# A change to a kernel

A Trainium2 kernel in Tile. Each change is traced through the code before it is run; then its result is given, and at the end why.

## The inputs

From the reference program:

~~~python
D_MODEL = 1024
BATCH = 1
SEQ = 256
DEPTH = 2
N_A_LAYERS = DEPTH // 2
N_B_LAYERS = DEPTH - N_A_LAYERS
DN_ALPHA = (2.0 * DEPTH) ** 0.25
DN_BETA = (8.0 * DEPTH) ** -0.25
LN_EPS = 1e-5
HEAD_NORM_EPS = 1e-6
MIX_WIDTH = D_MODEL
MEM_LEN = 256
MEM_HEADS = 4
MEM_HEAD_DIM = D_MODEL // 16
MEM_WIDTH = MEM_HEADS * MEM_HEAD_DIM
GLA_HEADS = 4
GLA_DV = (MIX_WIDTH - MEM_WIDTH) // GLA_HEADS
GLA_DK = GLA_DV // 2
GLA_GATE_RANK = 16
GLA_TAU = 16.0
GLA_CHUNK = 64
GLA_QK_WIDTH = GLA_HEADS * GLA_DK
GLA_V_WIDTH = GLA_HEADS * GLA_DV
DIL_PAIRS = ((128, 1), (512, 4), (2048, 16))
DIL_GROUPS = len(DIL_PAIRS)
DIL_SLOTS = 6
DIL_HEAD_DIM = (MIX_WIDTH - MEM_WIDTH) // DIL_SLOTS
DIL_BLOCK = 128
DIL_Q_WIDTH = DIL_GROUPS * DIL_SLOTS * DIL_HEAD_DIM
DIL_KV_WIDTH = DIL_SLOTS * DIL_HEAD_DIM
PEER_N_KEYS = 128
PEER_EXPERTS = PEER_N_KEYS * PEER_N_KEYS
PEER_HEADS = 8
PEER_TOPK = 16
PEER_QDIM = 256
PEER_HALF = PEER_QDIM // 2
PEER_TOKEN_BLOCK = 128
A_IN_WIDTH = A_M1
def setup_inputs(seed: int = 0) -> dict:
    key = jax.random.key(seed)
    ks = jax.random.split(key, 20)
    n = jax.random.normal
    D = D_MODEL
    return {
        'x': n(ks[0], (BATCH, SEQ, D), jnp.float32),
        'mem': n(ks[1], (BATCH, MEM_LEN, D), jnp.float32),
        'a_w_in': n(ks[2], (N_A_LAYERS, D, A_IN_WIDTH), jnp.float32) * D ** -0.5,
        'a_w_gate2': n(ks[3], (N_A_LAYERS, GLA_GATE_RANK, GLA_QK_WIDTH), jnp.float32) * GLA_GATE_RANK ** -0.5,
        'a_b_gate': 0.02 * n(ks[4], (N_A_LAYERS, GLA_QK_WIDTH), jnp.float32),
        'a_norm_g': 1.0 + 0.02 * n(ks[5], (N_A_LAYERS, GLA_V_WIDTH), jnp.float32),
        'b_w_in': n(ks[6], (N_B_LAYERS, D, B_IN_WIDTH), jnp.float32) * D ** -0.5,
        'shared_w_kv': n(ks[7], (D, 2 * DIL_KV_WIDTH), jnp.float32) * D ** -0.5,
        'w_mem_kv': n(ks[8], (DEPTH, D, 2 * MEM_WIDTH), jnp.float32) * D ** -0.5,
        'w_out': n(ks[9], (DEPTH, MIX_WIDTH, D), jnp.float32) * (MIX_WIDTH ** -0.5 * DN_BETA),
        'ln_mix_g': 1.0 + 0.02 * n(ks[10], (DEPTH, D), jnp.float32),
        'ln_mix_b': 0.02 * n(ks[11], (DEPTH, D), jnp.float32),
        'ln_ffn_g': 1.0 + 0.02 * n(ks[12], (DEPTH, D), jnp.float32),
        'ln_ffn_b': 0.02 * n(ks[13], (DEPTH, D), jnp.float32),
        'peer_w_q': n(ks[14], (DEPTH, D, PEER_HEADS * PEER_QDIM), jnp.float32) * D ** -0.5,
        'peer_sub_keys': n(ks[15], (DEPTH, 2, PEER_N_KEYS, PEER_HALF), jnp.float32) * PEER_HALF ** -0.5,
        'peer_u': n(ks[16], (DEPTH, PEER_EXPERTS, D), jnp.float32) * D ** -0.5,
        'peer_v': n(ks[17], (DEPTH, PEER_EXPERTS, D), jnp.float32) * (DN_BETA * PEER_HEADS ** -0.5),
    }
def setup_inputs(seed=0):
    import zlib
    import numpy as np
    out = dict(_drawn_inputs(seed))
    spreads = {}
    factors = {'a_b_gate': 8.0, 'a_norm_g': 22.514, 'mem': 2.753}
    for name, (base, spread) in spreads.items():
        noise = np.random.default_rng([zlib.crc32(name.encode()), seed]).standard_normal(out[name].shape)
        drawn = base * np.exp(spread * noise) if base else spread * noise
        out[name] = jnp.asarray(drawn.astype(out[name].dtype))
    for name, factor in factors.items():
        out[name] = (out[name] * factor).astype(out[name].dtype)
    return out
~~~

## The kernel

This version passes the check below. Parts that the changes do not touch are left out, as marked.

~~~python
import math
from contextlib import ExitStack
import concourse.bass as bass
import concourse.tile as tile
from concourse import mybir
from concourse.masks import make_identity
from concourse._compat import with_exitstack
F32 = mybir.dt.float32
F32R = mybir.dt.float32r
F16 = mybir.dt.float16
I32 = mybir.dt.int32
U32 = mybir.dt.uint32
AF = mybir.ActivationFunctionType
ALU = mybir.AluOpType
AX = mybir.AxisListType
PSUM = bass.MemoryType.PSUM
P = 128
D = 1024
T = 256
NT = 2
NC = 8
ALPHA = 4.0 ** 0.25
LN_EPS = 1e-5
HEAD_EPS = 1e-6
G_HEADS, G_DK, G_DV, G_RANK, G_CHUNK = 4, 96, 192, 16, 64
A_Q, A_K, A_V, A_R, A_G, A_M = 0, 384, 768, 1536, 2304, 2320
SLOTS = 6
HEADS, TOPK, KEYS = 8, 16, 128
CH = 32
RAW, SPL = 3, 4
LOAD, SPLIT = 2, 3
LATE = 3
MS, GA, DE = 1, 1, 4
BETW = 2
ABUF = 3
GSC = 2048.0
SLICE = 64
GHW = (1.14, 0.6, 0.6, 0.6)
class Trunk:
    def __init__(self, ctx, tc, args, out):
        self.ctx, self.tc, self.nc = ctx, tc, tc.nc
        self.a, self.out = args, out
        self.ev = []
        self.nw2 = self.nsplit = 0
        self.cons = ctx.enter_context(tc.tile_pool(name="cons", bufs=1))
        self.st = ctx.enter_context(tc.tile_pool(name="st", bufs=2))
        self.ps = ctx.enter_context(tc.tile_pool(name="ps", bufs=4, space=PSUM))
        self.dr = ctx.enter_context(tc.tile_pool(name="dr", bufs=1, space=bass.MemoryType.DRAM))
        self.pa = ctx.enter_context(tc.tile_pool(name="pa", bufs=1, space=PSUM))
    def do(self, f, *a):
        self.ev.append(("do", f, a, False, 0.0))
    def fill(self, weight, f, *a):
        self.ev.append(("do", f, a, True, weight))
    def free(self, k):
        self.ev.append(("free", k))
    def block(self, kind, src, use, part=0):
        self.ev.append(("blk", kind, src, use, part))
    def take(self):
        e, self.ev = self.ev, []
        return e
    @staticmethod
    def merge(main, side):
        whole = sum(e[4] for e in side)
        res, k, got = [], 0, 0.0
        for i, e in enumerate(main):
            res.append(e)
            while k < len(side) and got + side[k][4] / 2 <= (i + 1) * whole / len(main):
                got += side[k][4]
                res.append(side[k])
                k += 1
        return res + side[k:]
    @staticmethod
    def weave(main, plan):
        res, n = [], -1
        for e in main:
            res.append(e)
            if e[0] == "blk":
                n += 1
                for at, steps in plan:
                    if at == n:
                        res += steps
        return res
    def step(self, f, *a):
        return [("do", f, a, False, 0.0)]
    def drive(self, ev):
# ... lines 86 to 92 left out
        at = loaded = split = 0
        def load(upto):
            nonlocal loaded
            while loaded < min(len(loads), upto):
                raw[loaded] = self.load(loads[loaded][1], loads[loaded][2])
                loaded += 1
# ... lines 99 to 104 left out
        def splits(upto):
            nonlocal split
            while split < min(len(blocks), upto, caps[0] if caps else upto):
                load(unit[split] + 1)
                done[split] = self.split(*blocks[split][1:3], raw[unit[split]], blocks[split][4])
                split += 1
        self.ahead = lambda: load(RAW)
        post, later = None, None
        for e in ev:
# ... lines 114 to 132 left out
            post = e[3](*done.pop(at))
            at += 1
        while post or later:
            if later:
                later()
            later, post = (post() if post else None), None
    def load(self, kind, src):
        nc = self.nc
        r = self.st.tile([P, 2 * D], F32, name="raw", tag="raw", bufs=RAW)
        if kind[0] == "u":
            for i in range(4):
                nc.sync.dma_start(out=r[32 * i:32 * i + 32].rearrange("p (j c) -> p j c", c=256),
                                  in_=src[:, 256 * i:256 * i + 256].rearrange("(j p) c -> p j c", p=32))
            return r
        if kind in ("v", "vd"):
            n = src.shape[0] // P
            nc.sync.dma_start(out=r[:, :D * n].rearrange("p (b d) -> p b d", d=D),
                              in_=src.rearrange("(b p) d -> p b d", p=P))
            return r
        if kind == "vp":
            for i in range(4):
                nc.sync.dma_start(
                    out=r[32 * i:32 * i + 32].rearrange("p (c n) -> p c n", c=NC),
                    in_=src[256 * i:256 * i + 256].rearrange("(c q) n -> q c n", q=32))
            return r
        n = src.shape[1]
        r = r[:, :NC * n]
        nc.sync.dma_start(out=r.rearrange("p (c n) -> p c n", n=n), in_=src.rearrange("(c p) n -> p c n", p=P))
        return r
    def split(self, kind, src, r, part):
        nc = self.nc
        cols = kind in ("vp", "vq", "vc")
        if cols:
            n = src.shape[1] // (1 if kind == "vc" else 2)
            r = r.rearrange("p (c n) -> p c n", c=NC)[:, :, n * part:n * part + n]
        else:
            r = r[:, D * part:D * part + D]
        vector = kind[1:] == "d" or self.nsplit < 4
        self.nsplit += 1
        lo = (nc.vector if vector else nc.gpsimd).tensor_tensor
        if kind[0] == "u":
            l = self.st.tile([P, 8, 4, 32], F32R, name="ul", tag="sl", bufs=SPL)
            h = self.st.tile([P, 8, 4, 32], F32R, name="uh", tag="sh", bufs=SPL)
            t = self.st.tile([P, 8, 4, 32], F32, name="ut", tag="ut", bufs=2)
            nc.vector.transpose(t, r.rearrange("p (j c q) -> p c j q", j=4, c=NC))
            nc.scalar.activation(h, t, AF.Copy)
            lo(l, t, h, ALU.subtract)
            return h.rearrange("p c j q -> p c (j q)"), l.rearrange("p c j q -> p c (j q)")
        h = self.st.tile([P, D], F32R, name="vh", tag="sh", bufs=SPL)
        l = self.st.tile([P, D], F32R, name="vl", tag="sl", bufs=SPL)
        if cols:
            h, l = (x[:, :NC * n].rearrange("p (c n) -> p c n", c=NC) for x in (h, l))
        nc.scalar.activation(h, r, AF.Copy)
        lo(l, r, h, ALU.subtract)
        return h, l
    def mm3(self, out, sh, sl, mh, ml, start, stop, skip=False):
        mm = self.nc.tensor.matmul
        mm(out, lhsT=sh, rhs=mh, start=start, stop=False, skip_group_check=skip)
        mm(out, lhsT=sh, rhs=ml, start=False, stop=False, skip_group_check=skip)
        mm(out, lhsT=sl, rhs=mh, start=False, stop=stop, skip_group_check=skip)
    def w(self, shape=None, name="w"):
        return self.ps.tile(shape or [P, 512], F32, name=name, tag="w", bufs=4)
    def w2(self, shape=None, name="w2"):
        if "acc" in self.s:
            return self.w(shape, name)
        self.nw2 = (self.nw2 + 1) % 4
        return self.pa.tile(shape or [P, 512], F32, name=name, tag="acc%d%d" % divmod(self.nw2, 2), bufs=1)
    def proj_t(self, x, src, kind="vc", evac=None, part=0, late=False):
        def use(wh, wl):
            xh, xl = x()
            ps = self.w(name="pt")[:wh.shape[2], :T]
            for c in range(NC):
                self.mm3(ps, wh[:, c], wl[:, c], xh[:, c], xl[:, c], c == 0, c == NC - 1)
            return lambda: evac(ps) if late else (evac(ps), None)[1]
        self.block(kind, src, use, part)
    def proj_n(self, x, src, evac):
        hold = {}
        def use(part, wh, wl):
            xh, xl = x()
            wh = wh.rearrange("p (c n) -> p c n", n=256)
            wl = wl.rearrange("p (c n) -> p c n", n=256)
            for t in range(NT):
                if part == 0:
                    hold[t] = self.w(name="pn")
                for c in range(4):
                    k = 4 * part + c
                    self.mm3(hold[t][:, :256], xh[:, k, P * t:P * t + P], xl[:, k, P * t:P * t + P],
                             wh[:, c], wl[:, c], k == 0, k == NC - 1)
            if part:
                return lambda: ([evac(t, hold[t][:, :256]) for t in range(NT)], None)[1]
        for part in range(2):
            self.block("vn", src, lambda h, l, part=part: use(part, h, l), part)
    def consts(self):
        nc, c = self.nc, self.cons
        self.ident = c.tile([P, P], F32, name="ident")
        make_identity(nc, self.ident)
        self.places = c.tile([P, TOPK, TOPK], F16, name="places")
        nc.gpsimd.iota(self.places, pattern=[[1, TOPK], [0, TOPK]], base=0, channel_multiplier=0,
                       allow_small_or_imprecise_dtypes=True)
        self.eps_ln = c.tile([P, 1], F32, name="eps_ln")
        nc.vector.memset(self.eps_ln, LN_EPS)
        self.eps_hd = c.tile([P, 1], F32, name="eps_hd")
        nc.vector.memset(self.eps_hd, HEAD_EPS)
        self.keysT = c.tile([P, 2, P], F32, name="keysT")
        self.kmT = c.tile([P, 2, T], F32, name="kmT")
        self.vm = c.tile([P, NT, 256], F32, name="vm")
        self.away = self.dr.tile([P, CH, T], F32, name="away")
        self.spill = [self.dr.tile([T, D], F32, name=f"spill{i}") for i in range(3)]
    def root(self, s, v, scale, eps):
        n = v.shape[1]
        self.nc.scalar.activation(s[:, n:2 * n], v, AF.Sqrt, bias=eps, scale=scale)
    def newton(self, out, s, v, scale, eps):
        nc, n = self.nc, v.shape[1]
        ve, t, y = (s[:, n * k:n * k + n] for k in range(3))
        nc.vector.tensor_scalar(ve, v, scale, eps, op0=ALU.mult, op1=ALU.add)
        nc.vector.reciprocal(y, t)
        if n == 1:
            nc.vector.scalar_tensor_tensor(t, y, ve, y, op0=ALU.mult, op1=ALU.mult)
        else:
            nc.vector.tensor_tensor(t, y, y, ALU.mult)
            nc.vector.tensor_tensor(t, t, ve, ALU.mult)
        nc.vector.tensor_scalar(t, t, -0.5, 1.5, op0=ALU.mult, op1=ALU.add)
        nc.vector.tensor_tensor(out, y, t, ALU.mult)
    def pair(self, pool, tag):
        return (pool.tile([P, NC, T], F32R, name=tag + "h", tag=tag + "h", bufs=1),
                pool.tile([P, NC, T], F32R, name=tag + "l", tag=tag + "l", bufs=1))
    def transposed(self, dst, src, t):
        nc = self.nc
        h, l = dst
        ts = slice(P * t, P * t + P)
        for c in range(0, NC, 4):
            ps = self.w2([P, 4, P], name="tp")
            for k in range(4):
                nc.tensor.transpose(ps[:, k], src[:, P * (c + k):P * (c + k + 1)], self.ident)
            nc.scalar.activation(h[:, c:c + 4, ts], ps, AF.Copy)
            nc.vector.tensor_tensor(l[:, c:c + 4, ts], ps, h[:, c:c + 4, ts], ALU.subtract)
    def ln_load(self, g, b, n, tag):
        nc, s = self.nc, self.s
        if n == 0:
            r = s["ln"] = s["x"]
            s["squares"] = s["vv"].rearrange("p t d -> p (t d)")[:, :D]
        else:
            r = s["ln"] = self.pl.tile([P, 7, D], F32, name="rows", tag=tag, bufs=3 if tag == "big" else 1)
            s["squares"] = r[:, 6]
            for t in range(NT):
                nc.sync.dma_start(out=r[:, 2 + t], in_=self.spill[n - 1][P * t:P * t + P])
        nc.sync.dma_start(out=r[:, 0], in_=g.unsqueeze(0).to_broadcast([P, D]))
        nc.sync.dma_start(out=r[:, 1], in_=b.unsqueeze(0).to_broadcast([P, D]))
    def ln_parts(self, n, t):
        v = D if n == 1 else 256 * (2 if t == 0 else 3)
        return slice(0, v), slice(v, D)
    def ln_sums(self, n, t):
# ... lines 285 to 287 left out
        mv = s["mv", t] = self.cons.tile([P, 8], F32, name="mv", tag="mv", bufs=2)
# ... lines 289 to 298 left out
    def ln_side(self, n, t):
        nc, r, nm = self.nc, self.s["ln"], self.s["mv", t][:, 2:3]
        x, y, w = r[:, 2 + t], r[:, 4 + t], self.ln_parts(n, t)[1]
        nc.scalar.activation(y[:, w], x[:, w], AF.Identity, bias=nm)
        nc.gpsimd.tensor_tensor(y[:, w], y[:, w], r[:, 0, w], ALU.mult)
    def ln_root(self, n, t):
        nc, mv = self.nc, self.s["mv", t]
        rs = mv[:, 4:5]
        self.newton(rs, mv[:, 5:8], mv[:, 3:4], 1.0 / D, LN_EPS)
        y, w = self.s["ln"][:, 4 + t], self.ln_parts(n, t)[1]
        if n != 1:
            nc.scalar.activation(y[:, w], y[:, w], AF.Copy, scale=rs)
    def ln_norm(self, n, t):
        nc, s = self.nc, self.s
        r, mv = s["ln"], s.pop(("mv", t))
        x, y, b, rs = r[:, 2 + t], r[:, 4 + t], r[:, 1], mv[:, 4:5]
        v, w = self.ln_parts(n, t)
        if n % 2:
            if n != 1:
                nc.gpsimd.tensor_tensor(x[:, w], y[:, w], b[:, w], ALU.add)
            for p in [slice(0, 512), slice(512, v.stop)] if n == 3 and t else [v]:
                nc.vector.scalar_tensor_tensor(x[:, p], y[:, p], rs, b[:, p], op0=ALU.mult, op1=ALU.add)
            return
        x = x.rearrange("p (c i q) -> p i c q", c=8, q=32)
        for k in range(4):
            yk, bk = (a[:, 256 * k:256 * k + 256].rearrange("p (c q) -> p c q", q=32) for a in (y, b))
            if 256 * k < v.stop:
                nc.vector.scalar_tensor_tensor(x[:, k], yk, rs, bk, op0=ALU.mult, op1=ALU.add)
            else:
                nc.gpsimd.tensor_tensor(x[:, k], yk, bk, ALU.add)
    def ln_turn(self, n, t):
        r = self.s["ln"]
        if t == 0:
            self.xT = self.pair(self.cons, "xT")
        self.transposed(self.xT, r[:, 2 + t], t)
    def ln_out(self, n, t):
        nc, r = self.nc, self.s["ln"]
        y = r[:, 2 + t]
        if n % 2 == 0:
            y = r[:, 4 + t]
            nc.scalar.activation(y.rearrange("p (i c q) -> p c i q", c=8, q=32),
                                 r[:, 2 + t].rearrange("p (c i q) -> p c i q", c=8, q=32), AF.Copy)
        for w in ([slice(0, 512), slice(512, D)] if n == 3 and t else [slice(0, D)]):
            nc.sync.dma_start(out=(self.out[0] if n == 3 else self.spill[n])[P * t:P * t + P, w], in_=y[:, w])
    def finish(self, n, between=None):
        self.do(self.ln_sums, n, 0)
        if n != 1:
            self.do(self.ln_side, n, 0)
        self.do(self.ln_root, n, 0)
        self.do(lambda: [f() for f in self.s.pop("late")])
        self.do(self.ln_sums, n, 1)
        self.do(self.ln_norm, n, 0)
        if n != 1:
            self.do(self.ln_side, n, 1)
        if n == 3:
            self.do(self.ln_out, n, 0)
        self.do(self.ln_root, n, 1)
        self.do(self.ln_norm, n, 1)
        self.do(self.s.pop, "acc")
        if n < 3:
            turns = [("do", self.ln_turn, (n, t), False, 0.0) for t in range(NT)]
            if between:
                head = self.take()
                between()
                self.ev = head + self.weave(self.take(), [(BETW, turns)])
            else:
                self.ev += turns[:1]
                self.free(1)
                self.ev += turns[1:]
                self.free(2)
            self.do(self.ln_out, n, 0)
        self.do(self.ln_out, n, 1)
    def acc(self):
        return [[self.pa.tile([P, 512], F32, name=f"acc{t}{k}", tag=f"acc{t}{k}", bufs=1)
                 for k in range(2)] for t in range(NT)]
    def row_blocks(self, lhs, src, i, n, part=0, kind="v"):
        mm = self.nc.tensor.matmul
        first, last = i == 0, i == n - 1
        def tile(ah, al, vh, vl, t):
            acc = self.s["acc"][t]
            steps = [(a, v, k, st, sp)
                     for a, v, st, sp in ((ah, vh, first, False), (ah, vl, False, False), (al, vh, False, last))
                     for k in range(2)]
            if last:
                steps.sort(key=lambda e: e[2])
            for a, v, k, st, sp in steps:
                mm(acc[k], lhsT=a[:, P * t:P * t + P], rhs=v[:, 512 * k:512 * k + 512], start=st, stop=sp)
        def use(vh, vl):
            ah, al = lhs()
            tile(ah, al, vh, vl, 0)
            if i == n - LATE:
                one = self.cons.tile([P, 1], F32, name="one", tag="one", bufs=1)
                self.nc.scalar.activation(one, self.eps_ln, AF.Sqrt)
            if i < n - LATE:
                tile(ah, al, vh, vl, 1)
            else:
                self.s.setdefault("late", []).append(lambda: tile(ah, al, vh, vl, 1))
        self.block(kind, src, use, part)
    def mem_start(self, x, pair):
        s = self.s
        s["memT"] = pair
        for t in range(NT):
            self.transposed(pair, x[:, t], t)
    def mem_kv(self, l):
        nc, s = self.nc, self.s
        W = self.a["w_mem_kv"][l]
        for j in range(2):
            self.proj_t(lambda: s["memT"], W[:, :256], kind="vq", part=j,
                        evac=lambda ps, j=j: nc.scalar.activation(self.kmT[:, j], ps, AF.Copy))
        self.proj_n(lambda: s["memT"], W[:, 256:512],
                    lambda t, ps: nc.scalar.activation(self.vm[:, t], ps, AF.Copy))
    def mem_q(self, W):
        nc, s = self.nc, self.s
        def evac(j, ps):
            if j == 0:
                s["qmT"] = self.pl.tile([P, 2, T], F32, name="qmT")
            nc.scalar.activation(s["qmT"][:, j], ps, AF.Copy)
        for j in range(2):
            self.proj_t(lambda: self.xT, W, kind="vq", part=j, evac=lambda ps, j=j: evac(j, ps))
    def mem_attn(self, at):
        nc, s = self.nc, self.s
        def softmax(h):
            pl = self.pl
            j, b = divmod(h, 2)
            b *= 64
            sc = self.w2([P, NT, T], name="ms")
            for t in range(NT):
                nc.tensor.matmul(sc[:, t], lhsT=s["qmT"][b:b + 64, j, P * t:P * t + P],
                                 rhs=self.kmT[b:b + 64, j], start=True, stop=True)
            mx = pl.tile([P, 3, NT], F32, name="mmx", tag="mmx", bufs=2)
            nc.vector.tensor_reduce(mx[:, 0], sc, AX.X, ALU.max, negate=True)
            nc.vector.tensor_scalar(mx[:, 0], mx[:, 0], 0.125, None, op0=ALU.mult)
            p = pl.tile([P, NT, T], F32, name="mp", tag="mp", bufs=4)
            for t in range(NT):
# ... lines 433 to 435 left out
            for t in range(NT):
                nc.vector.tensor_scalar(p[:, t], p[:, t], mx[:, 2, t:t + 1], None, op0=ALU.mult)
            s["mp", h] = p
        def turn(h):
            p = s.pop(("mp", h))
            pt = self.w2([P, NT, T], name="mpt")
            for m in range(NT):
                for t in range(NT):
                    nc.tensor.transpose(pt[:, m, P * t:P * t + P], p[:, t, P * m:P * m + P], self.ident)
            pT = s["mpT", h] = self.pl.tile([P, NT, T], F32, name="mpT", tag="mpT", bufs=2)
            nc.scalar.activation(pT, pt, AF.Copy)
        def mix(j):
            po = self.w2(name="mo")
            for h in (2 * j, 2 * j + 1):
                pT = s.pop(("mpT", h))
                b = 64 * (h % 2)
                for m in range(NT):
                    nc.tensor.matmul(po[b:b + 64, :T], lhsT=self.vm[:, m, 64 * h:64 * h + 64], rhs=pT[:, m],
                                     start=m == 0, stop=m == 1)
            self.to_cat(6 + j, po[:, :T])
        return ([(at + h, self.step(softmax, h)) for h in range(4)]
                + [(at + 4, self.step(turn, 0) + self.step(turn, 1)), (at + 5, self.step(mix, 0)),
                   (at + 6, self.step(turn, 2) + self.step(turn, 3)), (at + 7, self.step(mix, 1))])
    def cat(self):
        s = self.s
        if "catT" not in s:
            s["catT"] = self.pair(self.pl, "mcT")
        return s["catT"]
    def to_cat(self, c, src):
        nc = self.nc
        h, l = self.cat()
        nc.scalar.activation(h[:, c], src, AF.Copy)
        nc.vector.tensor_tensor(l[:, c], src, h[:, c], ALU.subtract)
    def keys(self, l):
        nc = self.nc
        sk = self.pl.tile([P, 2, P], F32, name="sk")
        nc.sync.dma_start(out=sk, in_=self.a["peer_sub_keys"][l].rearrange("p n e -> n p e"))
        ps = self.w2([P, 2, P], name="kt")
        for p in range(2):
            nc.tensor.transpose(ps[:, p], sk[:, p], self.ident)
        nc.scalar.activation(self.keysT, ps, AF.Copy)
    def w_out(self, l):
        s, a = self.s, self.a
        def start():
            s["acc"] = self.acc()
            self.ln_load(a["ln_mix_g"][l], a["ln_mix_b"][l], 2 * l, "rows")
        self.do(start)
        for i, c in enumerate((6, 7, 0, 1, 2, 3, 4, 5)):
            self.row_blocks(lambda c=c: (s["catT"][0][:, c], s["catT"][1][:, c]),
                            a["w_out"][l, P * (c - i % 2):P * (c - i % 2) + 2 * P], i, NC, i % 2)
    def layer_a(self):
        nc, s, a = self.nc, self.s, self.a
        W = a["a_w_in"][0]
        xT = lambda: self.xT
        H = G_HEADS
        def start():
            pl = self.pl
            r = s["x"] = pl.tile([P, 6, D], F32, name="rows")
# ... lines 494 to 497 left out
            s["w2"] = pl.tile([G_RANK, 384], F32, name="w2")
            nc.sync.dma_start(out=s["w2"], in_=a["a_w_gate2"][0])
            s["bg"] = pl.tile([1, 384], F32, name="bg")
            nc.sync.dma_start(out=s["bg"], in_=a["a_b_gate"])
            s["one"] = pl.tile([1, P], F32, name="one")
            nc.vector.memset(s["one"], 1.0)
            tri = s["tri"] = pl.tile([P, P], F32, name="tri")
# ... lines 505 to 511 left out
            s["gT"] = pl.tile([G_RANK, T], F32, name="gT")
            s["cum"] = pl.tile([G_DK, H, T], F32, name="cum")
            for n in ("ep", "em", "ee"):
                s[n] = pl.tile([G_DK, H, T], F32, name=n)
            s["ken"] = pl.tile([P, NT, H, G_DK], F32, name="ken")
            s["vv"] = pl.tile([P, NT, 768], F32, name="vv")
            s["rr"] = pl.tile([P, NT, 768], F32, name="rr")
            s["o"] = pl.tile([P, NT, 768], F32, name="o")
            s["at"] = pl.tile([P, NT, H, P], F32, name="at")
            s["S"] = pl.tile([G_DK, H, 3, G_DV], F32, name="S")
            s["L"] = pl.tile([P, NT, 384], F32, name="L")
            s["ng"] = pl.tile([P, 768], F32, name="ng")
        self.do(start)
        def more():
            for t in range(NT):
                nc.sync.dma_start(out=s["x"][:, 4 + t], in_=a["mem"][0, P * t:P * t + P])
        def norm_g():
            nc.sync.dma_start(out=s["ng"], in_=a["a_norm_g"][0].unsqueeze(0).to_broadcast([P, 768]))
        self.proj_t(xT, W[:, A_G:A_G + G_RANK], evac=lambda ps: nc.scalar.activation(s["gT"], ps, AF.Copy))
        def gate():
            e = self.pl.tile([P, NT, 384], F32, name="lse")
            ps = [self.w2(name="gp")[:, :384] for t in range(NT)]
            for t in range(NT):
                nc.tensor.matmul(ps[t], lhsT=s["gT"][:, P * t:P * t + P], rhs=s["w2"], start=True, stop=False)
                nc.tensor.matmul(ps[t], lhsT=s["one"], rhs=s["bg"], start=False, stop=True)
                nc.scalar.activation(e[:, t], ps[t], AF.Abs)
            nc.scalar.activation(e, e, AF.Exp, scale=-1.0)
            nc.scalar.activation(e, e, AF.Ln, bias=1.0)
            for t in range(NT):
                nc.vector.scalar_tensor_tensor(s["L"][:, t], ps[t], 0.0, e[:, t], op0=ALU.min, op1=ALU.subtract)
        def decay():
# ... lines 543 to 558 left out
            dec = s["dec"] = self.pl.tile([G_DK, 4 * H], F32, name="dec")
            nc.vector.tensor_copy(dec.unsqueeze(2),
                                  s["ep"].rearrange("p h (n c) -> p (h n) c", c=G_CHUNK)[:, :, G_CHUNK - 1:])
        def qk(h, ps, is_q):
            if is_q:
                nc.vector.scalar_tensor_tensor(s["ep"][:, h], ps, G_DK ** -0.5, s["ep"][:, h],
                                               op0=ALU.mult, op1=ALU.mult)
            else:
                nc.vector.tensor_tensor(s["ee"][:, h], ps, s["ee"][:, h], ALU.mult)
                nc.vector.tensor_tensor(s["em"][:, h], ps, s["em"][:, h], ALU.mult)
# ... lines 569 to 578 left out
        def attn(t):
            ps = self.w2([P, H, P], name="ga")
            for h in range(H):
                nc.tensor.matmul(ps[:, h], lhsT=s["em"][:, h, P * t:P * t + P],
                                 rhs=s["ep"][:, h, P * t:P * t + P], start=True, stop=True)
            nc.gpsimd.memset(s["at"][:, t], 0.0)
            for h in range(H):
                nc.vector.copy_predicated(s["at"][:, t, h], s["tri"].bitcast(U32), ps[:, h])
        def ken(t):
            ps = self.w2(name="kn")[:, :384].rearrange("p (h k) -> p h k", h=H)
            for h in range(H):
                nc.tensor.transpose(ps[:, h], s["ee"][:, h, P * t:P * t + P], self.ident[:G_DK, :G_DK])
            nc.scalar.activation(s["ken"][:, t], ps, AF.Copy)
# ... lines 592 to 608 left out
        def outs(t, h2):
# ... lines 610 to 612 left out
                nc.tensor.matmul(ps[:, k], lhsT=s["at"][:, t, h], rhs=s["vv"][:, t, G_DV * h:G_DV * h + G_DV],
                                 start=True, stop=False, skip_group_check=True)
# ... lines 615 to 621 left out
            ss = self.pl.tile([P, 5, 2], F32, name="ss", tag="ss", bufs=2)
# ... lines 623 to 631 left out
        def mixT(c):
            ps = self.w2(name="mx")
            for t in range(NT):
                nc.tensor.transpose(ps[:, P * t:P * t + P], s["o"][:, t, P * c:P * c + P], self.ident)
            self.to_cat(c, ps[:, :T])
        def silu(t, ps, j):
            r = s["rr"][:, t, 256 * j:256 * j + 256]
            nc.scalar.activation(r, ps, AF.Silu)
            nc.gpsimd.tensor_tensor(r, r, s["ng"][:, 256 * j:256 * j + 256], ALU.mult)
# ... lines 641 to 643 left out
        step = self.step
# ... lines 645 to 654 left out
    def layer_b(self):
        nc, s, a = self.nc, self.s, self.a
        W, KV = a["b_w_in"][0], a["shared_w_kv"]
        xT = lambda: self.xT
        def masks(t):
            pl, n = self.pl, P * (t + 1)
            m = s["mask", t] = pl.tile([P, 3, n], F32, name=f"mask{t}")
            d = pl.tile([P, T], I32, name="mi", tag="mi", bufs=2)[:, :n]
            nc.gpsimd.iota(d, pattern=[[-1, n]], base=P * t, channel_multiplier=1)
            nc.gpsimd.memset(m[:, 0], 0.0)
            nc.gpsimd.affine_select(out=m[:, 0], in_=m[:, 0], pattern=[[1, n]],
                                    compare_op=ALU.is_ge, fill=-1e30, base=P - P * t, channel_multiplier=-1)
            for g, dil in ((1, 4), (2, 16)):
                r = pl.tile([P, T], I32, name="mr", tag="mr", bufs=2)[:, :n]
                nc.vector.tensor_scalar(r, d, dil - 1, None, op0=ALU.bitwise_and)
                nc.vector.tensor_scalar(m[:, g], r, 0, -1e30, op0=ALU.not_equal, op1=ALU.mult)
        def causal(t):
            m, n = s["mask", t], P * (t + 1)
            for g in range(3):
                nc.gpsimd.affine_select(out=m[:, g], in_=m[:, g], pattern=[[-1, n]],
                                        compare_op=ALU.is_ge, fill=-1e30, base=P * t, channel_multiplier=1)
        def start():
            pl = self.pl
            s["kT"] = pl.tile([P, SLOTS, T], F32, name="kT")
            s["vv"] = pl.tile([P, NT, 768], F32, name="vv")
# ... lines 680 to 687 left out
        def q_evac(j, g, ps):
            if g == 0:
                s["q", j] = self.pl.tile([P, 3, T], F32, name="qs", tag="qs", bufs=3)
            nc.scalar.activation(s["q", j][:, g], ps, AF.Copy)
        def scores(j, t):
# ... lines 693 to 703 left out
            sm = pl.tile([P, 3, T], F32, name="sm", tag="sm", bufs=2)
            sm = sm.rearrange("p g s -> p (g s)")[:, :3 * n].rearrange("p (g s) -> p g s", g=3)
            mx = pl.tile([P, 6], F32, name="dmx", tag="dmx", bufs=3)
# ... lines 707 to 723 left out
        def turn(j):
            ps = self.w2([P, 3, P], name="dt")
            p0, p1 = s.pop(("p", j, 0)), s.pop(("p", j, 1))
            nc.tensor.transpose(ps[:, 0], p0, self.ident)
            for k in range(2):
                nc.tensor.transpose(ps[:, 1 + k], p1[:, P * k:P * k + P], self.ident)
            pT = s["pT", j] = self.pl.tile([P, 3, P], F32, name="dpT", tag="dpT", bufs=2)
            nc.scalar.activation(pT, ps, AF.Copy)
        def mix(j):
            pT = s.pop(("pT", j))
            po = self.w2(name="do")
            v = lambda k: s["vv"][:, k, P * j:P * j + P]
            nc.tensor.matmul(po[:, 0:P], lhsT=v(0), rhs=pT[:, 0], start=True, stop=True)
            nc.tensor.matmul(po[:, P:T], lhsT=v(0), rhs=pT[:, 1], start=True, stop=False)
            nc.tensor.matmul(po[:, P:T], lhsT=v(1), rhs=pT[:, 2], start=False, stop=True)
            self.to_cat(j, po[:, :T])
# ... lines 740 to 744 left out
        step = self.step
# ... lines 746 to 754 left out
    def peer(self, l):
        nc, s, a = self.nc, self.s, self.a
        U, V = a["peer_u"][l], a["peer_v"][l]
        Wq = a["peer_w_q"][l]
        def start():
            pl = self.pl
            big = pl.tile([P, CH * T], F32, name="scr", tag="big", bufs=3)
# ... lines 762 to 765 left out
            s["gates"] = pl.tile([P, 4, T], F16, name="gates")
            s["io"] = pl.tile([P, P, 4], F16, name="io")
# ... lines 768 to 779 left out
        def q_evac(k, ps):
            qT = self.pl.tile([P, 2, T], F32, name="qT", tag="ah", bufs=ABUF)[:, 0]
            nc.scalar.activation(qT, ps, AF.Copy)
            def late():
                sp = self.w([P, NT, P], name="sp")
                for t in range(NT):
                    nc.tensor.matmul(sp[:, t], lhsT=qT[:, P * t:P * t + P], rhs=self.keysT[:, k % 2],
                                     start=True, stop=True)
                nc.scalar.activation(s["sc"][:, :, k], sp, AF.Copy)
            return late
# ... lines 790 to 794 left out
        def top(group, n):
            for vals, idx, x in group:
                if n == 2:
                    nc.vector.match_replace(x, vals[:, 0:8], x, -3e38)
                    continue
                o = slice(8, 16) if n > 2 else slice(0, 8)
                if n in (0, 3):
                    nc.vector.max(vals[:, o], x)
                else:
                    nc.vector.max_index(idx[:, o], vals[:, o], x)
        def route1(t, k, n):
            r = s["r"]
            top([(r["tv"][:, j], r["ti"][:, j], s["sc"][:, t, j]) for j in (k, k + 1)], n)
        def route2(t):
            r = s["r"]
            nc.vector.tensor_copy(r["tf"], r["ti"])
            tv = r["tv"].rearrange("p (h a) i -> p h a i", a=2)
            c = s["cand"].rearrange("p h (i j) -> p h i j", i=16)
            nc.vector.tensor_tensor(c, tv[:, :, 0].unsqueeze(3).to_broadcast([P, 8, 16, 16]),
                                    tv[:, :, 1].unsqueeze(2).to_broadcast([P, 8, 16, 16]), ALU.add)
        def route3(t, h, n):
            r = s["r"]
            top([(r["bv"][:, j], r["bj"][:, j], s["cand"][:, j]) for j in (h, h + 1)], n)
        def route4(t):
            r = s["r"]
            w, bv, ij = r["w"], r["bv"], r["ij"]
            nc.vector.tensor_tensor(w[:, 0], bv, bv[:, :, 0:1].to_broadcast([P, 8, 16]), ALU.subtract)
            nc.scalar.activation(w[:, 0], w[:, 0], AF.Exp)
            nc.vector.tensor_scalar(ij[:, 0], r["bj"], 4, None, op0=ALU.logical_shift_right)
            nc.vector.tensor_scalar(ij[:, 1], r["bj"], 15, None, op0=ALU.bitwise_and)
            nc.vector.tensor_copy(r["at"], ij)
        def spread(p, h):
            tf = s["r"]["tf"].rearrange("p (h a) i -> p h a i", a=2)
            nc.scalar.activation(s["idx"][:, p, h:h + 4], tf[:, h:h + 4, p].unsqueeze(3).to_broadcast([P, 4, 16, 16]),
                                 AF.Copy)
        def route5(t, p, k):
            r = s["r"]
            look = s["look"]
            if k == 0:
                nc.vector.tensor_tensor(look, r["at"][:, p].unsqueeze(2).to_broadcast([P, 8, 16, 16]),
                                        self.places[:, None].to_broadcast([P, 8, 16, 16]), ALU.is_equal)
            elif k == 1:
                nc.vector.tensor_tensor(look, look, s["idx"][:, p], ALU.mult)
            else:
                for n in (8, 4, 2):
                    nc.vector.tensor_tensor(look[:, :, :n], look[:, :, :n], look[:, :, n:2 * n], ALU.add)
                nc.vector.tensor_tensor(r["w"][:, 1 + p], look[:, :, 0], look[:, :, 1], ALU.add)
        def route6(t):
            r = s["r"]
            w, n = r["w"], r["n"]
            nc.vector.tensor_reduce(n[:, 0], w[:, 0], AX.X, ALU.add)
            nc.vector.reciprocal(n[:, 1], n[:, 0])
            nc.vector.tensor_tensor(w[:, 0], w[:, 0], n[:, 1].unsqueeze(2).to_broadcast([P, 8, 16]), ALU.mult)
        def route7(t):
            w = s["r"]["w"]
            ps = self.w([P, 3, P], name="rt")
            for k in range(3):
                nc.tensor.transpose(ps[:, k], w[:, k].rearrange("p a b -> p (a b)"), self.ident)
            g = s["gates"][:, :, P * t:P * t + P]
            nc.scalar.activation(g[:, 0], ps[:, 0], AF.Copy, scale=GSC)
            nc.vector.scalar_tensor_tensor(g[:, 1], ps[:, 0], GSC, g[:, 0], op0=ALU.mult, op1=ALU.subtract)
            nc.scalar.activation(g[:, 2:4], ps[:, 1:3], AF.Copy)
# ... lines 857 to 873 left out
        def away(k, hp):
            e = self.pl.tile([P, 2, T], F32, name="hs", tag="ah", bufs=ABUF)
            nc.scalar.activation(e, hp, AF.Gelu)
            nc.scalar.dma_start(out=self.away[:, k - 1:k + 1], in_=e)
        def back():
            g = s["gh", 3] = self.pl.tile([P, CH, T], F32, name="gh3", tag="big", bufs=3)
            for k in range(0, CH, 8):
                nc.scalar.dma_start(out=g[:, k:k + 8], in_=self.away[:, k:k + 8])
        def h_use(i, uh, ul):
            c, k = divmod(i, CH)
            if k == 0 and c < 3:
                s["gh", c] = self.pl.tile([P, CH, T], F32, name=f"gh{c}", tag="big", bufs=3)
# ... lines 886 to 903 left out
        GT, GS = 16, 8
        def g_hot(half, t0, k):
# ... lines 906 to 908 left out
            def of(k, n):
                return g[:, k].unsqueeze(2).to_broadcast([P, n4, n, 4])
            if k == 0:
                ob = self.pl.tile([P, n4, P, 4], F16, name="ob", tag="ob", bufs=2)
                nc.vector.tensor_tensor(ob, of(3, P), io.to_broadcast([P, n4, P, 4]), ALU.is_equal)
                s["hot", half, t0] = ob, self.pl.tile([P, 2, n4, 64, 4], F16, name="oa", tag="oa", bufs=2)
# ... lines 915 to 921 left out
        def g_sum(half, t0):
            a, b = t0 // GT * GT, t0 % GT // 4
            ob, oa = s["hot", half, a]
            ps = self.w2([P, GS, 64], name="gg")
            for k in range(GS):
                u, v = b + k // 4, k % 4
                for j in range(2):
                    nc.tensor.matmul(ps[:, k], lhsT=ob[:, u, :, v], rhs=oa[:, j, u, :, v], start=j == 0, stop=j == 1)
            s["gg", half, t0] = ps
        def g_mul(half, t0):
            ps = s.pop(("gg", half, t0))
            for c in range(2):
                g = ps[:, :, 32 * c:32 * c + 32].rearrange("p t a -> p a t")
                if half and c and t0 < 2 * SLICE:
                    u, v = divmod(t0, SLICE)
                    if v == 0:
                        s["kept", u] = self.cons.tile([P, CH, SLICE], F32, name="kept", tag="xTh" if u else "xTl", bufs=1)
                    nc.scalar.activation(s["kept", u][:, :, v:v + GS], g, AF.Copy)
                    continue
                gh = s["gh", 2 * half + c][:, :, t0:t0 + GS]
                nc.vector.tensor_tensor(gh, gh, g, ALU.mult)
        def g_kept(u, k):
            gh = s["gh", 3][:, k:k + 8, SLICE * u:SLICE * u + SLICE]
            nc.vector.tensor_tensor(gh, gh, s["kept", u][:, k:k + 8], ALU.mult)
        e_g = []
        for half in range(2):
            hot = [(half, t0, k) for t0 in range(0, T, GT) for k in range(4)]
            def heat(n):
                for _ in range(min(n, len(hot))):
                    self.fill(GHW[hot[0][2]], g_hot, *hot.pop(0))
            heat(4)
            for t0 in range(0, T, GT):
# ... lines 954 to 963 left out
            e_g.append(self.take())
        def a_split(i):
            c, k = divmod(i, CH)
            if i == 0:
                s["acc"] = self.acc()
            if l == 0 and i == 3 * CH + 6:
                self.mem_start(*s.pop("mem"))
            if l == 0 and i == 3 * CH + 2:
                x = self.st.tile([P, 2 * D], F32, name="memx", tag="raw", bufs=RAW)
                x = x.rearrange("p (t d) -> p t d", t=NT)
                nc.sync.dma_start(out=x, in_=a["mem"][0].rearrange("(t p) d -> p t d", p=P))
                pair = self.pl.tile([P, 2, NC, T], F32R, name="memT1", tag="big", bufs=3)
                s["mem"] = x, (pair[:, 0], pair[:, 1])
            if i == 3 * CH:
                self.ln_load(a["ln_ffn_g"][l], a["ln_ffn_b"][l], 2 * l + 1, "big")
            g = s["gh", c][:, k:k + 2]
            h = self.pl.tile([P, 2, T], F32R, name="ah", tag="ah", bufs=ABUF)
            lo = self.st.tile([P, 4, T], F32R, name="al", tag="ut", bufs=2)[:, :2]
            nc.scalar.activation(h, g, AF.Copy, scale=1.0 / GSC)
            nc.vector.scalar_tensor_tensor(lo, g, 1.0 / GSC, h, op0=ALU.mult, op1=ALU.subtract)
            for n in range(2):
                s["a", i + n] = (h[:, n], lo[:, n])
        e_v = []
        for c in range(4):
            for k in range(CH):
# ... lines 989 to 993 left out
                j = P * (i // 2 * 2)
                self.row_blocks(lambda i=i: s.pop(("a", i)), V[j:j + 2 * P], i, 128, i % 2,
                                "vd" if (i % 2 if c > 1 else i % 4) else "v")
            e_v.append(self.take())
        ev = e_q[:9] + self.merge(e_q[9:] + e_h[0] + e_h[1], e_r)
        ev += self.merge(e_h[2] + e_h[3][:-1], e_g[0]) + e_h[3][-1:]
        n = len(e_v[1]) // 4
        ev += self.merge(e_v[0] + [("do", back, (), True, 0.0)] + e_v[1][:n], e_g[1])
        ev += self.merge(e_v[1][n:-2], e_g[2]) + e_v[1][-2:]
        ev += e_v[2] + e_v[3]
        self.finish(2 * l + 1, (lambda: self.mem_kv(1)) if l == 0 else None)
        return ev + self.take()
    def phase(self, name, ev):
        hold = {}
        def enter():
            hold["cm"] = self.tc.tile_pool(name=name, bufs=1, reuse_waits="tile")
            self.pl = hold["cm"].__enter__()
        def leave():
            hold["cm"].__exit__(None, None, None)
            self.s.clear()
        return [("do", enter, (), False, 0.0)] + ev + [("do", leave, (), False, 0.0)]
    def build(self):
        self.s = {}
        ev = [("do", self.consts, (), False, 0.0)]
        for p in ("a", "p0", "b", "p1"):
            if p == "a":
                ev += self.phase("pha", self.layer_a())
            elif p == "b":
                ev += self.phase("phb", self.layer_b())
            else:
                ev += self.phase(p, self.peer(int(p[1])))
        with self.tc.manual_schedule():
            self.drive(ev)
@with_exitstack
def trunk(ctx: ExitStack, tc: tile.TileContext, out: bass.AP, **args):
    Trunk(ctx, tc, args, out).build()
_INS = ['x', 'mem', 'a_w_in', 'a_w_gate2', 'a_b_gate', 'a_norm_g', 'b_w_in', 'shared_w_kv', 'w_mem_kv', 'w_out',
        'ln_mix_g', 'ln_mix_b', 'ln_ffn_g', 'ln_ffn_b', 'peer_w_q', 'peer_sub_keys', 'peer_u', 'peer_v']
_OUTS = [((1, 256, 1024), 'float32')]
def kernel(**inputs):
# ... lines 1034 to 1040 left out
    for name in _INS:
        a = _np.ascontiguousarray(inputs[name])
        arrays[f"in_{name}_dram"] = a
        args[name] = nc.dram_tensor(f"in_{name}_dram", a.shape, _mybir.dt.from_np(a.dtype),
                                    kind="ExternalInput").ap()
    for i, (shape, dtype) in enumerate(_OUTS):
        dt = _mybir.dt.from_np(_np.dtype(dtype))
        args["out"] = nc.dram_tensor(f"out_{i}_dram", shape, dt, kind="ExternalOutput").ap()
# ... lines 1049 to 1054 left out
~~~

## The check

Each version is built for the chip and then run in the instruction-level simulator with its race detector on. The run must end, and the outputs must be finite and agree with the reference within bounds. A version can fail by a data race, a semaphore race, a deadlock, NaN or inf, wrong values, a read of memory that it has not written, or a refusal by the build. The simulator fills memory that was never written with NaN and refuses most reads of bytes that still belong to an earlier tile. Tile gives a tile its slot at its first write; tiles of one tag take their slots in the order in which the code first writes them, while other ready work may be reordered; a deadlock over slots is found when the kernel is built. The race detector takes semaphore waits and drains, with what follows from them, as order. Queue order serves between TensorE's matmuls and transposes, except in the row-tile case below; on another engine it does not order a compute instruction's write after an earlier compute instruction's read, whatever the distance. It also counts as data races, when nothing orders them, two engines on one PSUM bank and 32-partition quadrant, reads included; two matmuls from different row tiles of one tiling mode into one bank and quadrant; and two Pool instructions in which different Q7 cores both read or both write the same 16 partitions, the cores being counted from each operand's start partition. A wait on an engine's compute instruction covers its earlier compute instructions. Most reads of SBUF or PSUM bytes last written under another tensor's name are refused, padding included.

## Change 1, to the kernel above

~~~diff
--- before.py
+++ after.py
@@ -32,6 +32,7 @@
 LATE = 3
 MS, GA, DE = 1, 1, 4
 BETW = 2
+WARM = (16, 5)
 ABUF = 3
 GSC = 2048.0
 SLICE = 64
@@ -161,6 +162,9 @@
         return r
     def split(self, kind, src, r, part):
         nc = self.nc
+        if kind[0] == "f":
+            return (r.rearrange("p (c n) -> p c n", c=NC)[:, :, P * part:P * part + P] if kind == "fq" else
+                    r[:, D * part:D * part + D].rearrange("p (c n) -> p c n", c=4)), None
         cols = kind in ("vp", "vq", "vc")
         if cols:
             n = src.shape[1] // (1 if kind == "vc" else 2)
@@ -247,12 +251,15 @@
         nc.vector.tensor_scalar(ve, v, scale, eps, op0=ALU.mult, op1=ALU.add)
         nc.vector.reciprocal(y, t)
         if n == 1:
-            nc.vector.scalar_tensor_tensor(t, y, ve, y, op0=ALU.mult, op1=ALU.mult)
+            nc.vector.tensor_scalar(t, y, ve, y, op0=ALU.mult, op1=ALU.mult)
         else:
             nc.vector.tensor_tensor(t, y, y, ALU.mult)
             nc.vector.tensor_tensor(t, t, ve, ALU.mult)
         nc.vector.tensor_scalar(t, t, -0.5, 1.5, op0=ALU.mult, op1=ALU.add)
-        nc.vector.tensor_tensor(out, y, t, ALU.mult)
+        if n == 1:
+            nc.vector.tensor_scalar(out, t, y, None, op0=ALU.mult)
+        else:
+            nc.vector.tensor_tensor(out, y, t, ALU.mult)
     def pair(self, pool, tag):
         return (pool.tile([P, NC, T], F32R, name=tag + "h", tag=tag + "h", bufs=1),
                 pool.tile([P, NC, T], F32R, name=tag + "l", tag=tag + "l", bufs=1))
@@ -326,6 +333,10 @@
                 nc.vector.scalar_tensor_tensor(x[:, k], yk, rs, bk, op0=ALU.mult, op1=ALU.add)
             else:
                 nc.gpsimd.tensor_tensor(x[:, k], yk, bk, ALU.add)
+    def warm(self, n):
+        ps = self.w(name="warm")
+        for k in range(n):
+            self.nc.tensor.matmul(ps, lhsT=self.xT[0][:, 0, :P], rhs=self.xT[0][:, 0:2], start=True, stop=True)
     def ln_turn(self, n, t):
         r = self.s["ln"]
         if t == 0:
@@ -346,6 +357,8 @@
             self.do(self.ln_side, n, 0)
         self.do(self.ln_root, n, 0)
         self.do(lambda: [f() for f in self.s.pop("late")])
+        if n % 2 == 0:
+            self.do(self.warm, WARM[0])
         self.do(self.ln_sums, n, 1)
         self.do(self.ln_norm, n, 0)
         if n != 1:
@@ -363,6 +376,7 @@
                 self.ev = head + self.weave(self.take(), [(BETW, turns)])
             else:
                 self.ev += turns[:1]
+                self.do(self.warm, WARM[1])
                 self.free(1)
                 self.ev += turns[1:]
                 self.free(2)
@@ -399,6 +413,15 @@
         s["memT"] = pair
         for t in range(NT):
             self.transposed(pair, x[:, t], t)
+    def mem_turn(self, x, dst):
+        nc = self.nc
+        self.s["memT"] = dst
+        for t in range(NT):
+            for c in range(0, NC, 4):
+                ps = self.w2([P, 4, P], name="tp")
+                for k in range(4):
+                    nc.tensor.transpose(ps[:, k], x[:, t, P * (c + k):P * (c + k + 1)], self.ident)
+                nc.scalar.activation(dst[:, c:c + 4, P * t:P * t + P], ps, AF.Copy)
     def mem_kv(self, l):
         nc, s = self.nc, self.s
         W = self.a["w_mem_kv"][l]
@@ -407,6 +430,29 @@
                         evac=lambda ps, j=j: nc.scalar.activation(self.kmT[:, j], ps, AF.Copy))
         self.proj_n(lambda: s["memT"], W[:, 256:512],
                     lambda t, ps: nc.scalar.activation(self.vm[:, t], ps, AF.Copy))
+    def mem_kv_plain(self, l):
+        nc, s, mm = self.nc, self.s, self.nc.tensor.matmul
+        W, hold = self.a["w_mem_kv"][l], {}
+        def use_k(j, r):
+            ps = self.w(name="pt")[:, :T]
+            for c in range(NC):
+                mm(ps, lhsT=r[:, c], rhs=s["memT"][:, c], start=c == 0, stop=c == NC - 1)
+            return lambda: (nc.scalar.activation(self.kmT[:, j], ps, AF.Copy), None)[1]
+        def use_v(part, r):
+            for t in range(NT):
+                if part == 0:
+                    hold[t] = self.w(name="pn")
+                for c in range(4):
+                    k = 4 * part + c
+                    mm(hold[t][:, :256], lhsT=s["memT"][:, k, P * t:P * t + P], rhs=r[:, c],
+                       start=k == 0, stop=k == NC - 1)
+            if part:
+                return lambda: ([nc.scalar.activation(self.vm[:, t], hold[t][:, :256], AF.Copy)
+                                 for t in range(NT)], None)[1]
+        for j in range(2):
+            self.block("fq", W[:, :256], lambda r, _, j=j: use_k(j, r), j)
+        for part in range(2):
+            self.block("fn", W[:, 256:512], lambda r, _, part=part: use_v(part, r), part)
     def mem_q(self, W):
         nc, s = self.nc, self.s
         def evac(j, ps):
@@ -454,8 +500,8 @@
                                      start=m == 0, stop=m == 1)
             self.to_cat(6 + j, po[:, :T])
         return ([(at + h, self.step(softmax, h)) for h in range(4)]
-                + [(at + 4, self.step(turn, 0) + self.step(turn, 1)), (at + 5, self.step(mix, 0)),
-                   (at + 6, self.step(turn, 2) + self.step(turn, 3)), (at + 7, self.step(mix, 1))])
+                + [(at + 5, self.step(turn, 0) + self.step(turn, 1)), (at + 7, self.step(mix, 0)),
+                   (at + 8, self.step(turn, 2) + self.step(turn, 3)), (at + 10, self.step(mix, 1))])
     def cat(self):
         s = self.s
         if "catT" not in s:
@@ -967,13 +1013,12 @@
             if i == 0:
                 s["acc"] = self.acc()
             if l == 0 and i == 3 * CH + 6:
-                self.mem_start(*s.pop("mem"))
+                self.mem_turn(*s.pop("mem"))
             if l == 0 and i == 3 * CH + 2:
                 x = self.st.tile([P, 2 * D], F32, name="memx", tag="raw", bufs=RAW)
                 x = x.rearrange("p (t d) -> p t d", t=NT)
                 nc.sync.dma_start(out=x, in_=a["mem"][0].rearrange("(t p) d -> p t d", p=P))
-                pair = self.pl.tile([P, 2, NC, T], F32R, name="memT1", tag="big", bufs=3)
-                s["mem"] = x, (pair[:, 0], pair[:, 1])
+                s["mem"] = x, self.pl.tile([P, NC, T], F32, name="memT1", tag="big", bufs=3)
             if i == 3 * CH:
                 self.ln_load(a["ln_ffn_g"][l], a["ln_ffn_b"][l], 2 * l + 1, "big")
             g = s["gh", c][:, k:k + 2]
@@ -1001,7 +1046,7 @@
         ev += self.merge(e_v[0] + [("do", back, (), True, 0.0)] + e_v[1][:n], e_g[1])
         ev += self.merge(e_v[1][n:-2], e_g[2]) + e_v[1][-2:]
         ev += e_v[2] + e_v[3]
-        self.finish(2 * l + 1, (lambda: self.mem_kv(1)) if l == 0 else None)
+        self.finish(2 * l + 1, (lambda: self.mem_kv_plain(1)) if l == 0 else None)
         return ev + self.take()
     def phase(self, name, ev):
         hold = {}
~~~

### Trace

1. The diff, hunk by hunk.
- `WARM = (16, 5)`: matmul counts.
- `split`: kinds "fq" and "fn" return a view of the "raw" tile and `None`, with no "sh"/"sl" tiles.
- `newton`, n == 1: two VectorE ops become `tensor_scalar` with pointer scalars from `mv`.
- `warm`: a PSUM tile of tag "w" [128, 512], written by matmuls reading `self.xT[0]`, never read.
- `finish`: `warm(16)` after the "late" matmuls for n = 0, 2; `warm(5)` after `ln_turn(n, 0)` when `between` is None.
- `mem_turn`: transposes into `w2` tiles, copies into F32 `dst`.
- `mem_kv_plain`: plain fp32 matmuls on raw weights, tag "w", writes `kmT` and `vm`.
- `mem_attn`: weave positions move up to at+10.
- `a_split`: "memT1" becomes [128, 8, 256] F32, tag "big".
- `peer`: `between` calls `mem_kv_plain(1)`.

2. Which `finish` calls reach the second `warm`? `peer` passes `between` for n = 1, and n = 3 skips `if n < 3`. The calls for n = 0 and n = 2 are in the left-out parts of `layer_a` and `layer_b`. The `else` branch with `self.free(1)` has only those two possible users, so at least one of them takes it.

3. What does the first `warm(16)` read? `lhsT=self.xT[0][:, 0, :P]` is [128, 128]; `rhs=self.xT[0][:, 0:2]` is [128, 2, 256], 512 columns, one bank. The event runs before `ln_turn(n, 0)`, so `self.xT` is the pair that fed this layer's projections, with both token halves written. Is tag "xTh" still its own? `kept` takes "xTh"/"xTl" only inside `peer`; for n = 2 the current pair came from `ln_turn(1, 0)` and `ln_turn(1, 1)`, after `kept`. All bytes read are written under that tile. The extra reads delay the release of "xTh"; the next pair's first write in `ln_turn` comes later in program order, so no cycle forms.

4. What does the second `warm(5)` read? The event order is `turns[:1]`, `warm`, `free(1)`, `turns[1:]`. `ln_turn(n, 0)` executes `self.xT = self.pair(self.cons, "xT")`, a new tile "xTh" [128, 8, 256] F32R with `bufs=1`. `transposed(self.xT, ..., 0)` sets `ts = slice(0, 128)` and writes `h[:, c:c + 4, ts]` for c = 0 and 4: columns 0 to 127 of every chunk, bytes 0 to 511 of each 1024-byte chunk row.

5. `warm` looks up `self.xT` when its event runs, so it sees the new pair. `lhsT` reads chunk 0, columns 0 to 127: written. `rhs` reads chunks 0 and 1, columns 0 to 255. Who writes columns 128 to 255 of the new tile? Only `ln_turn(n, 1)` with `ts = slice(128, 256)`, which stands in `turns[1:]`, after `warm`. Dependencies follow trace order, so that later write waits for the read instead of preceding it. Could `drive` reorder the events? The deciding lines of `drive` are left out; both are "do" events placed in list order, and the printed lines show no swap. Bytes 512 to 1023 and 1536 to 2047 of each partition still hold the previous "xTh" tile, since the tag has one slot. The first of the five matmuls therefore reads bytes of an earlier tile, which the simulator refuses. That the result is unused does not remove the read.

6. Does the build fail earlier over "w" slots? At n = 0, 2 the out-projection uses the `pa` accumulators; each `warm` tile is written by TensorE alone and is released after its last matmul. In `ln_turn`, "acc" has been popped, so `w2` uses the acc tags. No slot is held against a later reader. At n = 1, "w" tiles: `use_k` two "pt" tiles, each evacuated by the returned post, then `hold[0]`, `hold[1]`; four slots cover them. Repeated `start=True, stop=True` writes into one bank come from one row tile on TensorE, which the check orders by queue.

7. Are the matmul operands legal? `warm` uses F32R on both sides, both from `h`, written by an `activation` into F32R. Its `rhs` is three-dimensional against a two-dimensional `ps` with the same 512 elements; whether the builder accepts that mismatch, the Trainium skill does not say, so a refusal remains a small open possibility. `mem_kv_plain` uses F32 for `r` and `memT` alike, K = 128, N = 256 fp32, 1 KiB inside one bank.

8. Views in `split`. "fq": `load` falls to the default branch, n = 256, `r[:, :2048]` laid out (c n) with c = 8. The view `[:, :, 128*part : +128]` gives [128, 8, 128], so `ps` holds 128 features of `kmT[:, j]`. "fn": part 0 takes columns 0 to 1023, chunks 0 to 3; part 1 chunks 4 to 7, matching `k = 4 * part + c`. `start=k == 0` falls on each `hold[t]`, which has its own bank. Indices agree. The "raw" tile is now read by TensorE at use time rather than at split time, so it lives longer among `RAW = 3` slots. Only two loads are involved if parts share a load; the lines of `drive` that group loads are left out. The early return skips `nsplit`, which is far past 4 by then.

9. `mem_turn`: x is "memx", loaded at i = 98, read at i = 102. For t = 0, 1 and c = 0, 4 the four copies cover all of `dst` [128, 8, 256]. "acc" is in `s`, so `w2` gives tag "w"; each `ps` is read by ScalarE only. "memT1" shrinks from 16 KiB to 8 KiB per partition under a tag sized by 32 KiB tiles. Every byte is written before `use_k` reads it.

10. `newton` with n == 1: `(y * ve) * y` and `t * y` equal the old products. Both pointer scalars are fp32 [128, 1] columns of `mv` starting at partition 0, which meets what the Trainium skill's "VectorE: DVE Perf Modes" states: two such scalars in one instruction must share a dtype. Same-engine ordering comes from Tile's semaphores, and values are unchanged.

11. `mem_attn`: order stays turn(0), turn(1), mix(0), turn(2), turn(3), mix(1), so the two "mpT" slots are freed before reuse, and four "mp" slots hold four softmaxes. `weave` drops a step whose position exceeds the block count; `at` and the block lists are left out, so whether at+10 exists cannot be read here. A dropped `mix(1)` would leave `catT[:, 7]` unwritten, again a read of unwritten memory.

12. Weighing. Steps 8 to 10 close. Build refusals or slot deadlocks (steps 6 to 8) are only possible and rest on unseen lines. The read in step 5 is certain on every schedule: `rhs=self.xT[0][:, 0:2]` covers columns 128 to 255 of a fresh one-slot tile before `ln_turn(n, 1)` writes them. The forecast is a refused read of bytes still belonging to the earlier "xTh" tile, at the first `warm(5)`.

Verdict before the run: it reads memory that it has not written, or goes out of bounds (chance of passing: 7 in 100).

### Result

The version read memory that it had not written, or went out of bounds.

~~~text
RuntimeError: Attempt to read data for sbuf tensor xTh_1536 (id: 152) accessed memory that's potentially conflicting with
  - xTh_113 (line 264, id: 21)
~~~

## Trying a fix

Step 5 found this: the refused tile xTh_1536 is the fresh pair read by `warm(5)`, and xTh_113 (line 264, in `pair`) the earlier holder of its one slot. A repair must read 512 columns that `ln_turn(n, 0)` has already written.

~~~diff
--- before.py
+++ after.py
@@ -337,5 +337,5 @@
         ps = self.w(name="warm")
         for k in range(n):
-            self.nc.tensor.matmul(ps, lhsT=self.xT[0][:, 0, :P], rhs=self.xT[0][:, 0:2], start=True, stop=True)
+            self.nc.tensor.matmul(ps, lhsT=self.xT[0][:, 0, :P], rhs=self.xT[0][:, 0:4, :P], start=True, stop=True)
     def ln_turn(self, n, t):
         r = self.s["ln"]
~~~

The new operand takes columns 0 to 127 of chunks 0 to 3, all written by `ln_turn(n, 0)`, and still fills 4 x 128 = 512 output columns. Both `warm` calls stay. The rows are now strided against a flat `ps`, a small risk of refusal. The build already passed, so slot deadlocks are unlikely, but the plain memory projection and the shifted `mem_attn` steps may hide a later fault. Chance of passing: 84 in 100.

The patched version passed the check.

The run confirms that `rhs=self.xT[0][:, 0:4, :P]` clears the refusal; the patched version was not run on a chip. It cures the fault, adds no order, and keeps both `warm` calls and 512 columns per matmul. "is the fresh pair" is inexact: `xTh_1536` is the pair's high tile. "must read 512 columns that `ln_turn(n, 0)` has already written" is too strict: another tile already written would serve. No printed line repeats the slip.

## Why change 1 failed

The check decides the case: most reads of SBUF or PSUM bytes last written under another tensor's name are refused, and this one is, even though its result is unused. Before the change no printed line read the unfilled half of this pair: `build` appends the next phase, whose projection blocks use it, after the events of `finish`, both turns included. By the code only the checker objects: the "warm" tile is never read, and the next accumulation group in that bank opens with `start=True`. A chip was not run.

The trace in hindsight. Steps 4 and 5 decided it, and their byte ranges recount correctly. The failing version built and reached the simulator, so the three-dimensional `rhs` was accepted and no slot deadlock formed, which settles those doubts of steps 6 to 8. The patched version differs only in `warm`, so at+10 of step 11 brings no fault in the simulator, and its strided `rhs` was accepted too. Step 2 rested on left-out calls of `finish`, step 5 on the left-out part of `drive`, step 8 on how loads are grouped, step 11 on unseen block counts. Step 3 spelled out where the pair came from for n = 2 only; for n = 0 that rests on left-out lines.

To carry over. When dummy matmuls are added to keep TensorE warm, find which tile the operand name points to when the event runs, and confirm that every column read has been written under that tile. A name rebound to a tile that is only partly filled fails this test, however many slots its tag has, unless the read stays inside the filled part.
